# A change to a kernel

A Trainium2 kernel in raw Bass. Each change is traced through the code before it is run; then its result is given, and at the end why.

## The inputs

From the reference program:

~~~python
D_MODEL = 1024
BATCH = 1
SEQ = 256
DEPTH = 2
N_META = 16
CHUNK = 128
PAD = CHUNK
ROPE_THETA = 10000.0
EPS = 1e-6
LB_FLOOR = 1e-30
RET_HEADS = 4
RET_DK = 128
RET_DV = 256
HG_HEADS = 8
HG_DK = 128
HG_DV = 128
DA_HEADS = 8
DA_DH = 64
DA_DV = 2 * DA_DH
N_BRANCH = 3
BRANCH_WIDTH = 1024
D_FF = 2816
CONV_W = 3
Q_BLOCK = 128
MASK_VALUE = -1e30
RET_QK_W = RET_HEADS * RET_DK
RET_V_W = RET_HEADS * RET_DV
HG_K_W = HG_HEADS * HG_DK
HG_V_W = HG_HEADS * HG_DV
DA_QK_W = DA_HEADS * 2 * DA_DH
DA_V_W = DA_HEADS * DA_DV
IN_SPLITS = (RET_QK_W, RET_QK_W, RET_V_W, RET_V_W, HG_K_W, HG_K_W, HG_V_W, HG_V_W, DA_QK_W, DA_QK_W, DA_V_W, N_BRANCH * D_MODEL)
IN_WIDTH = sum(IN_SPLITS)
F32 = jnp.float32
N_EVEN = (DEPTH + 1) // 2
N_ODD = DEPTH // 2
MEM_LEN = 256
NORM_EPS = 1e-6
MLA_HEADS = 8
MLA_NOPE = 64
MLA_ROPE = 32
MLA_QK = MLA_NOPE + MLA_ROPE
MLA_V = 64
MLA_Q_RANK = 384
MLA_KV_RANK = 256
ROPE_BASE = 10000.0
RW_HEADS = 8
RW_HEAD = 64
RW_DIM = RW_HEADS * RW_HEAD
def setup_inputs(seed=0):
    out = dict(first_inputs(seed))
    for name, value in second_inputs(seed + 1).items():
        if name != "x":
            out[name + "_2"] = value
    return out
def setup_inputs(seed=0):
    import zlib
    import numpy as np
    out = dict(_drawn_inputs(seed))
    spreads = {}
    factors = {'da_subln_g': 2.749,
     'ffn_conv_b': 3.36,
     'mla_q_norm_2': 6.647,
     'mla_kv_norm_2': 3.754,
     'mla_q_hnorm_2': 7.172,
     'mla_k_hnorm_2': 7.194,
     'rw_a0_2': 2.961,
     'rw_ln_b_2': 6.118,
     'ssm_conv_b_2': 3.108,
     'xa_norm_x_2': 7.274,
     'xa_norm_mem_2': 5.133,
     'xa_q_hnorm_2': 8.0,
     'xa_k_hnorm_2': 6.944}
    for name, (base, spread) in spreads.items():
        noise = np.random.default_rng([zlib.crc32(name.encode()), seed]).standard_normal(out[name].shape)
        drawn = base * np.exp(spread * noise) if base else spread * noise
        out[name] = __import__('jax').numpy.asarray(drawn.astype(out[name].dtype))
    for name, factor in factors.items():
        out[name] = (out[name] * factor).astype(out[name].dtype)
    return out
~~~

## The kernel

This version passes the check below. Parts that the changes do not touch are left out, as marked.

~~~python
import math
from contextlib import ExitStack
import numpy as np
import concourse.bass as bass
from concourse import mybir
F32 = mybir.dt.float32
F32R = mybir.dt.float32r
I32 = mybir.dt.int32
U8 = mybir.dt.uint8
ALU = mybir.AluOpType
ACT = mybir.ActivationFunctionType
X = mybir.AxisListType.X
P = 128
NT = 272
NM = 16
PW = 25300
NS = 256
MLT, ADD, SUB, MAX, MIN = ALU.mult, ALU.add, ALU.subtract, ALU.max, ALU.min
# ... lines 19 to 30 left out
    at, plan = 0, {}
# ... lines 32 to 39 left out
    at, plan = 0, {}
# ... lines 41 to 47 left out
    at, plan = 0, {}
# ... lines 49 to 69 left out
    def sig(self, name, *points):
        return self.up(name, 1, points)
# ... lines 72 to 75 left out
    def at(self, *point):
        return self.value[point] if self.counted else (None, 1)
# ... lines 78 to 80 left out
class Lane:
# ... lines 82 to 91 left out
    def do(self, name, *a):
        f = self.part.get(name)
        if f is not None:
            f(self, *a)
    def bg(self, name, *a):
        f = self.part.get(name)
        return iter(()) if f is None else f(self, *a)
    def run(self, fg, bg=None, rate=0.0):
# ... lines 100 to 106 left out
def drain(bg):
    for _ in bg:
        pass
def chain(*gens):
    for g in gens:
        yield from g
def mix(a, b, every):
    n = 0
    for _ in a:
        n += 1
        if n % every == 0:
            next(b, None)
        yield
    yield from b
# ... lines 121 to 131 left out
def program(nc, A, out_ap, ctx):
# ... lines 133 to 135 left out
    sig, at, last, landed = points.sig, points.at, points.last, points.landed
# ... lines 137 to 140 left out
    with nc.sbuf_tensor("xh", [P, 8, NT], F32R) as XH, nc.sbuf_tensor("xl", [P, 8, NT], F32R) as XL:
        pass
    XF = sb("xf", [P, 2 * 8 * NT])
# ... lines 144 to 150 left out
    TB = sb("tb", [P, 2, NT])
# ... lines 152 to 157 left out
    with nc.sbuf_tensor("pool", [P, PW], F32) as POOL:
        pass
    with nc.sbuf_tensor("hidh", [P, 22, NT], F32R) as HIDH, nc.sbuf_tensor("hidl", [P, 22, NT], F32R) as HIDL:
        pass
    with nc.sbuf_tensor("below", [P, 8192], F32), nc.sbuf_tensor("x2h", [P, 8, NS], F32R) as X2H, \
            nc.sbuf_tensor("x2l", [P, 8, NS], F32R) as X2L:
        pass
    banks = [ctx.enter_context(nc.psum_tensor(f"pb{i}", [P, 512], F32)) for i in range(8)]
# ... lines 166 to 177 left out
    def vc(n, j=0, rows=(0, P)):
        at_, _ = plan[n]
        return vec[rows[0]:rows[1], at_ + j:at_ + j + 1]
    ident, ones = C("ident"), C("ones")
    EPS6, EPSL, ONE, E20 = sm[:, 60:61], sm[:, 61:62], sm[:, 62:63], sm[:, 59:60]
    def mm(e, out, l, r, a, z):
        return e.matmul(out, lhsT=l, rhs=r, start=a, stop=z, skip_group_check=True)
# ... lines 185 to 194 left out
        elif f in (ACT.Exp, ACT.Ln):
# ... lines 196 to 198 left out
        elif f in (ACT.Sigmoid, ACT.Sin):
            E.table = "other"
    def act(E, o, i, f, scale=1.0, bias=0.0, acc=None):
# ... lines 202 to 204 left out
        return E.e.activation(o, i, f, bias=bias, scale=scale, accum_out=acc)
# ... lines 206 to 261 left out
    def pe_project(E, p):
        e, rr = E.e, E.banks(len(p.js))
        for k0, kn in p.chunks:
            for mi, r in enumerate(rr):
# ... lines 266 to 270 left out
                for k in range(kn):
# ... lines 272 to 277 left out
                    xh, xl = operand(E, p, kk)
# ... lines 279 to 324 left out
    def linear(E, name, W, KT, c0, cn, x, n, kind, bg=None, rate=0.0, j0=0, **aux):
# ... lines 326 to 356 left out
        if j == p.aux["tiles"] - 1:
# ... lines 358 to 367 left out
        if j == p.aux["tiles"] - 1:
# ... lines 369 to 372 left out
        if j == p.aux["tiles"] - 1:
            pe_turn(E, p, j)
    def g_tm(E, p, j, r, g):
        E.banks((j > 0) + (j == p.aux["tiles"] - 1))
# ... lines 377 to 439 left out
    def a_rsqrt(E, n, feat=1024):
# ... lines 441 to 505 left out
        act(E, tmp, tmp, ACT.Exp, scale=-1.0).then_inc(*sig(name))
        e.wait_ge(*last(name))
        act(E, tmp, tmp, ACT.Ln, bias=ONE).then_inc(*sig(name, key))
    def a_sigm(E, x, scale, name, key):
        e = E.e
        act(E, x, x, ACT.Exp, scale=-scale).then_inc(*sig(name))
        e.wait_ge(*last(name))
        act(E, x, x, ACT.Ln, bias=ONE[0:x.shape[0]]).then_inc(*sig(name))
        e.wait_ge(*last(name))
        act(E, x, x, ACT.Exp, scale=-1.0).then_inc(*sig(name, key))
# ... lines 516 to 594 left out
        for hp in range(4):
# ... lines 596 to 618 left out
        for hp in range(4):
# ... lines 620 to 864 left out
        def __init__(self, name, heads, maps, q, k, v, qtiles, ktiles, causal, probs, turned, row, bk, st0, lam=None,
                     ready=(), vready=()):
# ... lines 867 to 937 left out
    def v_att(E, a, values):
        e = E.e
        for u in range(len(a.units) + 1):
            if u < len(a.units):
# ... lines 942 to 956 left out
                if a.maps == 2:
# ... lines 958 to 962 left out
                    e.scalar_tensor_tensor(out=pb[0:nq, 0, 0:nk], in0=pb[0:nq, 0, 0:nk], scalar=st[0:nq, 4:5],
                                           in1=pb[0:nq, 1, 0:nk], op0=MLT, op1=SUB).then_inc(
# ... lines 965 to 990 left out
    def a_att(E, a, values):
        e = E.e
        for u in range(len(a.units) + 1):
# ... lines 994 to 1005 left out
            if u:
# ... lines 1007 to 1018 left out
                if qi == len(a.qtiles) - 1:
                    if values == "norm":
# ... lines 1021 to 1027 left out
                        if hh:
                            e.wait_ge(*at("at_out", a.name, hh - 1))
                        e.wait_ge(*at("at_ms", a.name, hh))
                        act(E, rs[:, 1, 0:NT], banks[5][:, 0:NT], ACT.Ln, scale=1.0 / 128, bias=EPS6).then_inc(*sig("at_rs"))
                        e.wait_ge(*last("at_rs"))
                        act(E, rs[:, 1, 0:NT], rs[:, 1, 0:NT], ACT.Exp, scale=-0.5).then_inc(
                            *sig("at_rs", ("at_rs", a.name, hh)))
                    else:
# ... lines 1036 to 1038 left out
                        e.activation(a.dst(hh), banks[a.bk[3 + hh % 2]][r0:r0 + a.v(0, 0).shape[1], 0:a.nq_all],
                                     ACT.Copy).then_inc(*sig("at_out_a", ("at_out", a.name, hh)))
# ... lines 1041 to 1051 left out
        for hh in range(8):
# ... lines 1053 to 1062 left out
    def v_rope(E, dst, tmp, B, cc, ss, scale, name, freed, done):
        e = E.e
        own(E, name)
        e.scalar_tensor_tensor(out=tmp, in0=B, scalar=scale, in1=ss, op0=MLT, op1=MLT).then_inc(*sig(name, freed))
        e.scalar_tensor_tensor(out=dst, in0=dst, scalar=scale, in1=cc, op0=MLT, op1=MLT).then_inc(*sig(name))
# ... lines 1068 to 1071 left out
        for hh in range(8):
# ... lines 1073 to 1084 left out
    def pe_ret(E, li):
        e = E.e
        for hh in range(4):
            for i, buf in enumerate((RQ, RK)):
# ... lines 1089 to 1093 left out
                else:
                    e.wait_ge(*at("at_out", f"da{li}", 7))
# ... lines 1096 to 1128 left out
        for hh in range(4):
# ... lines 1130 to 1151 left out
    def a_ret(E, li):
        e = E.e
        for hh in range(4):
# ... lines 1155 to 1159 left out
            for e2 in range(2):
                e.wait_ge(*at("rt_o", li, hh, e2))
                e.activation(RO[:, 2 * hh + e2, :], banks[(7, 3)[e2]][:, 0:NT], ACT.Copy).then_inc(
# ... lines 1163 to 1175 left out
            act(E, rs[:, 0, 0:NT], banks[4][:, 0:NT], ACT.Ln, scale=1.0 / 256, bias=EPS6).then_inc(*sig("rt_rs"))
            e.wait_ge(*last("rt_rs"))
            act(E, rs[:, 0, 0:NT], rs[:, 0, 0:NT], ACT.Exp, scale=-0.5).then_inc(*sig("rt_rs", ("rt_rs", li, hh)))
            yield
    def a_gates(E, li):
# ... lines 1181 to 1183 left out
        e.wait_ge(*at("at_out", f"da{li}", 7))
# ... lines 1185 to 1230 left out
    def a_taps(E, p, j, ch, dst, r, g):
        e, (cw, cb) = E.e, p.aux["conv"]
        e.wait_ge(*at("mm", g))
        act(E, dst, banks[r % 3][:, 0:NT], ACT.Identity, scale=vc(cw, 3 * ch + 2), bias=vc(cb, ch)).then_inc(
# ... lines 1235 to 1250 left out
        E.rest = [("sig", j)]
    def a_glu_rest(E, name):
        e = E.e
        for what, j in E.rest:
# ... lines 1255 to 1260 left out
            else:
                e.wait_ge(*at("hid", name, j))
                slot = FT[:, CV_[q], :] if E.conv else FT[:, 2 + j % 4, 0:NS]
                e.activation(HIDH[:, j, 0:slot.shape[1]], slot, ACT.Copy).then_inc(*sig("hid_hi", ("hh", name, j)))
        E.rest = []
    def v_glu_lo(E, name):
        e = E.e
        for j in E.lo:
# ... lines 1269 to 1271 left out
            e.tensor_tensor(HIDL[:, j, 0:n], slot, HIDH[:, j, 0:n].bitcast(F32), SUB).then_inc(
                *sig("hid_lo", ("xl", E.ep + 1, j), ("lo_done", name, j)))
        E.lo = []
# ... lines 1275 to 1284 left out
        E.rest = []
# ... lines 1286 to 1288 left out
        E.rest = [("sig", j)]
# ... lines 1290 to 1295 left out
        E.rest = [("part", j)]
# ... lines 1297 to 1304 left out
        E.rest = [("part", j)]
# ... lines 1306 to 1321 left out
        E.rest = [("part", j)]
# ... lines 1323 to 1331 left out
        E.rest = [("part", j)]
# ... lines 1333 to 1335 left out
        E.rest, E.lo, E.conv = [], [], conv is not None
# ... lines 1337 to 1345 left out
    MEM = pv(PW - 2048, [8, NS])
# ... lines 1347 to 1353 left out
    def a_second(E):
# ... lines 1355 to 1357 left out
        e.dma_start(MEM, A["mem"].rearrange("p (k t) -> p k t", t=NS)).then_inc(*landed("mem"))
        e.dma_start(POSI, A["pos"].broadcast_to([96, NS])).then_inc(*landed("mem", ("mem",)))
# ... lines 1360 to 1372 left out
    def v_side(E):
# ... lines 1374 to 1400 left out
        for k in range(8):
            m = e.tensor_tensor(MEM[:, k, :], MEM[:, k, :], rs[:, 0, 0:NS], MLT)
            if k % 2:
                m.then_inc(*sig("side_v", ("memn", k)))
                yield
    def a_side(E):
# ... lines 1407 to 1411 left out
        act(E, C3[:, :], C3[:, :], ACT.Sin, scale=0.5).then_inc(*sig("side_a"))
# ... lines 1413 to 1417 left out
        for k in range(8):
            act(E, SQM[:, k, :], MEM[:, k, :], ACT.Square).then_inc(*sig("side_a", ("mem_sq", k)))
# ... lines 1420 to 1422 left out
        e.wait_ge(*at("nx", E.ep, 7))
        act(E, rs[:, 0, 0:NS], banks[7][:, 0:NS], ACT.Ln, scale=1.0 / 1024, bias=EPS6).then_inc(*sig("side_a"))
        e.wait_ge(*last("side_a"))
        act(E, rs[:, 0, 0:NS], rs[:, 0, 0:NS], ACT.Exp, scale=-0.5).then_inc(*sig("side_a", ("mem_rs",)))
# ... lines 1427 to 1439 left out
    K0, V0 = pv(17664, [4, NS]), pv(20480, [2, 512])
    KS = PB[:, :, :].rearrange("p a b -> p (a b)")[:, 0:1024].rearrange("p (a b) -> p a b", b=NS)
    VS = RSb[:, 0:1024].rearrange("p (a b) -> p a b", b=512)
    CK, CV = pv(2048, [4, NS]), pv(3072, [2, 512])
    K1_, V1_ = pv(PW - 2048, [4, NS]), pv(PW - 1024, [2, 512])
# ... lines 1445 to 1465 stand in the diff
        n = x.shape[1]
        E.e.activation(BX[0:x.shape[0], 2, 0:n], x, ACT.Square).then_inc(*sig(name, key))
    def a_rs1(E, bank, rows, n, feat, name, key, slot=0):
        e, x = E.e, rs[0:rows, slot, 0:n]
        act(E, x, banks[bank][0:rows, 0:n], ACT.Ln, scale=1.0 / feat, bias=EPS6[0:rows]).then_inc(*sig(name))
        e.wait_ge(*last(name))
        act(E, x, x, ACT.Exp, scale=-0.5).then_inc(*sig(name, key))
    def a_key_norm(E, i, K_, bank):
# ... lines 1474 to 1476 left out
        for j in range(4):
# ... lines 1478 to 1480 left out
            yield
            e.wait_ge(*at("kn_ms", i, j))
            if before:
                e.wait_ge(*at("kn", *before))
            a_rs1(E, bank, P, NS, 128, "kn_rs", ("kn_rs", i, j))
# ... lines 1486 to 1493 stand in the diff
            if j:
                e.wait_ge(*at("kn_rs", i, j - 1))
            mm(e, banks[bank][:, 0:NS], ones, BX[:, 2, 0:NS], True, True).then_inc(*sig("kn_ms", ("kn_ms", i, j)))
            yield
            yield
    def v_key_norm(E, i, K_, bank):
        e = E.e
        for j in range(4):
# ... lines 1502 to 1504 left out
            e.scalar_tensor_tensor(out=K_[:, j, :], in0=K_[:, j, :], scalar=vc(f"xk{i}"), in1=rs[:, 0, 0:NS], op0=MLT,
                                   op1=MLT).then_inc(*sig("kn", ("kn", i, j)))
            yield
    def g_move_kv(E):
# ... lines 1509 to 1512 left out
        e.wait_ge(*at("at_out", "mla", 7))
        e.tensor_copy(KS, K0)
        e.tensor_copy(VS, V0).then_inc(*sig("kv_kept", ("kv_kept",)))
# ... lines 1516 to 1520 left out
    def cross_parts(i):
        K_, V_ = ((CK, CV), (K1_, V1_))[i]
# ... lines 1523 to 1540 left out
    def a_qnorm(E, i):
        e = E.e
        Q_ = cross_parts(i)[0]
        for j in range(4):
# ... lines 1545 to 1551 left out
            else:
                e.wait_ge(*at("nx", E.ep, 7))
# ... lines 1554 to 1568 left out
    def v_qnorm(E, i):
# ... lines 1570 to 1585 left out
    def v_cross(E, i):
        Q_, O_, a, b = cross_parts(i)
        return v_att(E, a, "copy"), v_att(E, b, "copy")
    def a_cross(E, i):
# ... lines 1590 to 1604 left out
    def a_lat(E, p, j, r, g):
        if j < 5:
            E.e.wait_ge(*at("mm", g))
            E.e.activation(CL[:, j, :], banks[r % 3][:, 0:NS], ACT.Copy).then_inc(*sig("out_a", ("out", r), ("lat", j)))
# ... lines 1609 to 1615 left out
    def a_latent(E):
        e = E.e
        for i, (a0, kn, gn, feat) in enumerate(LATENT):
            if i:
                e.wait_ge(*at("cn_ms", 0))
            else:
                e.wait_ge(*at("memn", 7))
# ... lines 1623 to 1659 left out
        for hh in range(8):
# ... lines 1661 to 1680 left out
        for hh in range(8):
# ... lines 1682 to 1686 left out
    def a_heads(E):
        for hh in range(8):
            E.e.wait_ge(*at("uk", hh))
            E.e.activation(KH[0:64, hh, :], banks[5 + hh % 2][0:64, 0:NS], ACT.Copy).then_inc(*sig("heads_a", ("kh", hh)))
            yield
        for ti in range(2):
            E.e.wait_ge(*at("uv", ti))
            E.e.activation(VH[:, ti, :], banks[3 + ti][:, :], ACT.Copy).then_inc(*sig("heads_a", ("vh", ti)))
# ... lines 1695 to 1697 left out
        for hh in range(8):
# ... lines 1699 to 1715 left out
        for hh in range(8):
# ... lines 1717 to 1733 left out
        for hh in range(8):
# ... lines 1735 to 1745 left out
    def mla():
# ... lines 1747 to 1755 left out
    def v_mla(E):
        yield from mix(v_mla_prep(E, 0), v_mla_prep(E, 1), 1)
        yield from v_att(E, mla(), "copy")
    def a_mla(E):
# ... lines 1760 to 1763 left out
    def a_rr(E, p, j, r, g):
        E.got += 1
        if j % 2:
            E.e.wait_ge(*at("mm", g))
            E.e.activation(RR[:, j, :], banks[r % 3][:, 0:NS], ACT.Copy).then_inc(*sig("out_a", ("out", r), ("rr", j)))
# ... lines 1769 to 1778 left out
    AR = pv(17408, [4, 512]).rearrange("p j (c x t) -> p j c x t", c=2, x=2)
    BT, KT_ = pv(19456, [4, NS]), pv(20480, [4, NS])
    VT, TK_ = pv(21504, [2, 512]), pv(14336, [2, 512])
    UU, WW = pv(7168, [512]), pv(12800, [512])
    SS = lam_in[:, 0:256].rearrange("p (j v) -> p j v", j=4)
    EP, EM, EA = pv(1024, [4, NS]), pv(2048, [4, NS]), pv(3072, [4, NS])
    DEC = sm[:, 48:52]
    LRS = [pv(0, [8, 512]), XF[:, 0:4096].rearrange("p (a b) -> p a b", b=512)]
    XX, XTS, YY = pv(4096, [8, P]), [pv(5120, [8, P]), pv(8704, [8, P])], pv(6144, [8, P])
    YO = pv(16384, [4, NS])
# ... lines 1789 to 1794 left out
    def fours(b):
        return banks[b][:, :].rearrange("p (h t) -> p h t", h=4)
    def mask4(i):
        return msk[:, i, :].unsqueeze(1).broadcast_to([P, 4, P])
    def v_shift(E):
        e = E.e
        for i, j in enumerate(ORDER14):
# ... lines 1802 to 1807 left out
            e.tensor_scalar(tmp[:, 0:1], x[:, 0:1], -1.0, None, MLT).then_inc(*sig("shift"))
            e.wait_ge(*last("shift"))
            e.scalar_tensor_tensor(out=x, in0=tmp, scalar=vc("mu", j), in1=x, op0=MLT, op1=ADD).then_inc(
                *sig("shift", ("shift", j)))
            yield
    def a_shift(E):
# ... lines 1814 to 1818 left out
    def v_rw_prep(E):
# ... lines 1820 to 1822 left out
        e.tensor_scalar(x, x, 1.0, None, ADD).then_inc(*sig("rw_v"))
        e.wait_ge(*last("rw_v"))
        e.reciprocal(x, x).then_inc(*sig("rw_v"))
        e.wait_ge(*last("rw_v"))
        e.tensor_scalar(x, x, -2.0, 1.0, MLT, ADD).then_inc(*sig("rw_v", ("tanh",)))
        e.tensor_scalar(XG, XG, -44.0, None, MAX).then_inc(*sig("rw_v", ("xg_cap",)))
        yield
        for kind, (rows, x, dst) in enumerate(LORA[0:2]):
            for q in range(2):
# ... lines 1832 to 1836 left out
                m.then_inc(*sig("rw_v", ("lora_v", kind, q)))
                if q:
                    e.wait_ge(*last("rw_v"))
                    e.tensor_scalar(dst, dst, -44.0, None, MAX).then_inc(*sig("rw_v", ("lora_cap", kind)))
# ... lines 1841 to 1843 left out
        e.tensor_scalar(TMP, CW, -math.exp(-0.5), None, MLT).then_inc(*sig("rw_v"))
        e.wait_ge(*last("rw_v"))
        for j in range(4):
            m = e.tensor_tensor_scan(CW[:, j, :], ONE.broadcast_to([P, NS]), TMP[:, j, :], 0.0, MLT, ADD)
        m.then_inc(*sig("rw_v", ("cum",)))
# ... lines 1849 to 1852 left out
        m.then_inc(*sig("rw_v", ("kk",)))
        yield
        yield
        for q in range(2):
            yield
            e.wait_ge(*at("kk_ms", q))
            e.tensor_scalar(TMP[:, 2 * q:2 * q + 2, :], pairs(7), 1e-24, None, MAX).then_inc(*sig("rw_v", ("kk_n", q)))
# ... lines 1860 to 1862 left out
        e.tensor_tensor(KK, KK, TMP, MLT).then_inc(*sig("rw_v"))
        e.wait_ge(*last("rw_v"))
# ... lines 1865 to 1867 left out
        m.then_inc(*sig("rw_v"))
        e.wait_ge(*last("rw_v"))
        e.scalar_tensor_tensor(out=RK1, in0=TMP, scalar=1.0, in1=RK1, op0=ADD, op1=MLT)
        e.tensor_tensor(AA, AA, KK, MLT).then_inc(*sig("rw_v", ("rw_k",)))
        yield
    def a_rw_prep(E):
        e = E.e
        e.wait_ge(*at("shift", 13))
        act(E, XW[0:64, :], XW[0:64, :], ACT.Exp, scale=2.0).then_inc(*sig("rw_a", ("tanh_e",)))
# ... lines 1877 to 1886 left out
        for q in range(2):
            yield
            e.wait_ge(*at("lora", 2, q))
            e.activation(GG[:, 2 * q:2 * q + 2, :], pairs(7), ACT.Copy).then_inc(*sig("rw_a", ("gg", q)))
            yield
        e.wait_ge(*at("kk"))
        act(E, KSQ, KK, ACT.Square).then_inc(*sig("rw_a", ("kk_sq",)))
# ... lines 1894 to 1899 left out
        act(E, TMP, TMP, ACT.Ln, scale=float(2 ** 20)).then_inc(*sig("rw_a"))
        e.wait_ge(*last("rw_a"))
        act(E, TMP, TMP, ACT.Exp, scale=-0.5, bias=E20).then_inc(*sig("rw_a", ("kk_rs",)))
# ... lines 1903 to 1907 left out
        before = None
# ... lines 1909 to 1930 left out
        yield
        yield
    def pe_lr(E, c, hh):
        e, j, r = E.e, hh // 2, slice(64 * (hh % 2), 64 * (hh % 2) + 64)
        b, cs = (3, 0)[c] + hh % 2, slice(c * P, (c + 1) * P)
# ... lines 1936 to 1942 stand in the diff
    def v_lr(E, c, hh):
        e, b = E.e, (3, 0)[c] + hh % 2
        e.wait_ge(*at("lr_s", c, hh))
        e.copy_predicated(LRS[c][:, hh, :].rearrange("p (a b t) -> p a b t", a=2, b=2),
                          msk[:, 15:17, :].unsqueeze(1).broadcast_to([P, 2, 2, P]),
                          banks[b][:, :].rearrange("p (a b t) -> p a b t", a=2, b=2)).then_inc(*sig("rw_v", ("lr", c, hh)))
    def pe_xx(E, c):
        e, cs = E.e, slice(c * P, (c + 1) * P)
        for q in range(2):
            r, b = slice(64 * q, 64 * q + 64), (5, 0)[c] + q
            if c:
                e.wait_ge(*at("lr", 1, 6 + q))
            for j in range(4):
                m = mm(e, banks[b][:, j * P:(j + 1) * P], AR[r, j, c, 0, :], BT[r, j, cs], True, True)
            m.then_inc(*sig("rw_xx", ("xx_s", c, q)))
    def v_first(E, c):
        e, XT = E.e, XTS[c]
        for q in range(2):
            hs = slice(4 * q, 4 * q + 4)
            e.wait_ge(*at("xx_s", c, q))
            e.copy_predicated(XX[:, q:8:2, :], mask4(8), fours((5, 0)[c] + q)).then_inc(*sig("rw_v"))
            e.wait_ge(*at("lr", c, 7))
            e.copy_predicated(XT[:, hs, :], mask4(0), LRS[c][:, hs, 0:P]).then_inc(*sig("rw_v", ("inv", c, q, 0)))
    def pe_yy(E, c, lv):
        e = E.e
        for q in range(2):
            e.wait_ge(*at("inv", c, 1 if lv == 1 else q, lv - 1))
            if lv > 1:
                e.wait_ge(*at("yy", c, lv - 1, q))
            elif c:
                e.wait_ge(*at("yy", 0, 6, q))
            for i in range(4):
                hh = 4 * q + i
                m = mm(e, banks[3 + q][:, i * P:(i + 1) * P], LRS[c][:, hh, 0:P], XX[:, hh, :], True, True)
            m.then_inc(*sig("rw_yy", ("yy_s", c, lv, q)))
    def a_yy(E, c, lv):
        for q in range(2):
# ... lines 1980 to 1982 left out
            E.e.activation(YY[:, 4 * q:4 * q + 4, :], fours(3 + q), ACT.Copy).then_inc(*sig("rw_a", ("yy", c, lv, q)))
    def pe_merge(E, c, lv):
        e, XT = E.e, XTS[c]
        for q in range(2):
            e.wait_ge(*at("yy", c, lv, q))
            if lv < 6:
                if lv > 1:
                    e.wait_ge(*at("xm", c, lv - 1, q))
                elif q and c == 0:
# ... lines 1992 to 2001 left out
    def v_merge(E, c, lv):
        e, XT = E.e, XTS[c]
        for q in range(2):
            hs = slice(4 * q, 4 * q + 4)
            e.wait_ge(*at("xt_s", c, lv, q))
            if lv < 6:
                e.copy_predicated(XX[:, hs, :], mask4(8 + lv), fours(M1[q])).then_inc(*sig("rw_v", ("xm", c, lv, q)))
# ... lines 2009 to 2076 stand in the diff
            e.wait_ge(*at("out", r))
        e.wait_ge(*at("rw_ar"))
        for c in range(2):
            for j in range(4):
                m = e.transpose(banks[c][:, j * P:(j + 1) * P], RV1[:, j, c * P:(c + 1) * P], ident)
            m.then_inc(*sig("rw_turn", ("vt_t", c)))
        for i, src in enumerate((BT, KT_)):
            for j in range(4):
                m = e.transpose(banks[(2, 7)[i]][:, j * P:(j + 1) * P], src[:, j, 0:P], ident)
            m.then_inc(*sig("rw_turn", ("tk_t", i)))
        for hh in range(8):
            pe_lr(E, 0, hh)
# ... lines 2089 to 2112 stand in the diff
            for i in range(2):
                m = mm(e, banks[5 + q][:, i * NS:(i + 1) * NS], C("bones"), YO[:, 2 * q + i, :], True, True)
            m.then_inc(*sig("rw_mean", ("mean", q)))
        e.wait_ge(*at("var_sq"))
        for q in range(2):
# ... lines 2118 to 2126 stand in the diff
            e.tensor_tensor(EP[:, :, cs], CW[:, :, cs], mid, SUB)
            e.tensor_tensor(EM[:, :, cs], mid, CW[:, :, cs], SUB)
            e.tensor_tensor(EA[:, :, c * P + 1:(c + 1) * P], CW[:, :, c * P:(c + 1) * P - 1],
                            CW[:, :, m0:m0 + 1].broadcast_to([P, 4, P - 1]), SUB)
            if c == 0:
                e.tensor_scalar(EA[:, :, 0:1], CW[:, :, 63:64], -1.0, None, MLT)
# ... lines 2133 to 2142 stand in the diff
            e.scalar_tensor_tensor(out=AR[:, :, c, 0, :], in0=KK[:, :, cs], scalar=-1.0, in1=EA[:, :, cs], op0=MLT, op1=MLT)
            e.tensor_tensor(AR[:, :, c, 1, :], R_[:, :, cs], EP[:, :, cs], MLT)
        e.tensor_tensor(BT, AA, EM, MLT)
        e.tensor_tensor(KT_, RK1, EM, MLT)
        e.tensor_tensor(DEC.unsqueeze(2), CW[:, :, P + 63:P + 64], CW[:, :, 63:64], SUB).then_inc(*sig("rw_v", ("rw_ar",)))
        e.wait_ge(*last("rw_v"))
        e.memset(LRS[0], 0.0).then_inc(*sig("rw_v"))
        e.wait_ge(*last("rw_v"))
        for hh in range(8):
            v_lr(E, 0, hh)
        v_first(E, 0)
# ... lines 2154 to 2170 stand in the diff
                m.then_inc(*sig("rw_v", ("bonus",)))
        for q in range(2):
            hs = slice(2 * q, 2 * q + 2)
            e.wait_ge(*at("bonus_s", q))
            e.tensor_tensor(T1_[:, hs, :], pairs(3 + q), RV1[:, hs, :], MLT).then_inc(*sig("rw_v"))
        for q in range(2):
            e.wait_ge(*at("mean", q))
            hs = slice(2 * q, 2 * q + 2)
            e.scalar_tensor_tensor(out=YO[:, hs, :], in0=pairs(5 + q), scalar=-1.0 / 64, in1=YO[:, hs, :], op0=MLT,
                                   op1=ADD).then_inc(*sig("rw_v", ("centred", q)))
        e.wait_ge(*at("var"))
        for j in range(4):
            m = e.scalar_tensor_tensor(out=YO[:, j, :], in0=YO[:, j, :], scalar=vc("lng", j), in1=T2_[:, j, :], op0=MLT, op1=MLT)
        m.then_inc(*sig("rw_v"))
        e.wait_ge(*last("rw_v"))
        for j in range(4):
            m = e.scalar_tensor_tensor(out=YO[:, j, :], in0=YO[:, j, :], scalar=vc("lnb", j), in1=T1_[:, j, :], op0=ADD, op1=ADD)
# ... lines 2188 to 2198 stand in the diff
            e.wait_ge(*at("vt_t", c))
            e.activation(VT[:, c, :], banks[c][:, :], ACT.Copy).then_inc(*sig("rw_a", ("vt", c)))
        for i in range(2):
            e.wait_ge(*at("tk_t", i))
# ... lines 2203 to 2213 stand in the diff
        act(E, BX[:, :, 0:NS], YO, ACT.Square).then_inc(*sig("rw_a", ("var_sq",)))
        for q in range(2):
            e.wait_ge(*at("var_s", q))
            act(E, T2_[:, 2 * q:2 * q + 2, :], pairs(5 + q), ACT.Ln, scale=1.0 / 64, bias=EPSL).then_inc(*sig("rw_a"))
        e.wait_ge(*last("rw_a"))
        act(E, T2_, T2_, ACT.Exp, scale=-0.5).then_inc(*sig("rw_a", ("var",)))
    def g_rw_main(E):
        e = E.e
        e.wait_ge(*at("mm", E.g - 1))
        e.memset(LRS[1], 0.0).then_inc(*sig("lr_zero", ("lr_zero",)))
# ... lines 2224 to 2230 left out
    def v_dt(E, p, j, r, g):
# ... lines 2232 to 2235 left out
        e.tensor_scalar(CUM, CUM, vc("sdt", 0, (0, 32)), None, ADD).then_inc(*sig("dt_v", ("dt_x",)))
# ... lines 2237 to 2243 left out
        e.tensor_tensor_scan(CUM, ONE[0:32].broadcast_to([32, NS]), CUM, 0.0, MLT, ADD).then_inc(*sig("dt_v", ("dt",)))
    def a_dt(E, p, j, r, g):
# ... lines 2246 to 2249 left out
        act(E, DT, DT, ACT.Exp, scale=-1.0).then_inc(*sig("dt_s"))
        e.wait_ge(*last("dt_s"))
        act(E, DT, DT, ACT.Ln, bias=ONE[0:32]).then_inc(*sig("dt_s", ("dt_l",)))
        act(E, sm[0:32, 52:53], vc("sal", 0, (0, 32)), ACT.Exp).then_inc(*sig("dt_s", ("dt_a",)))
# ... lines 2254 to 2261 left out
    def v_steps(E):
# ... lines 2263 to 2272 left out
    def v_x(E, p, j, r, g):
# ... lines 2274 to 2277 left out
        e.tensor_scalar(c, o[:, 0:NS], vc("scw", w0 + 3), vc("scb", j), MLT, ADD).then_inc(*sig("x_taps"))
# ... lines 2279 to 2286 left out
        E.xrest = [j]
# ... lines 2288 to 2294 left out
        E.xrest = []
    def a_x(E, p, j, r, g):
        a_x_end(E)
        E.xrest = [j]
    def a_x_end(E):
        for j in E.xrest:
            E.e.wait_ge(*at("x_taps", j))
            act(E, TB[:, j % 2, 0:NS], BX[:, j % 2, 0:NS], ACT.Tanh).then_inc(*sig("x_tanh", ("x_tanh", j)))
            if j < 16:
                E.xdone = j + 1
        E.xrest = []
    def pe_x(E, p, j, r, g):
        pe_x_end(E)
        E.xrest = [j]
# ... lines 2309 to 2312 left out
        E.xrest = []
# ... lines 2314 to 2342 left out
        live, ready, hh = [], [], 0
# ... lines 2344 to 2376 left out
    def a_ssd_turned(E, j):
        if j % 2:
            E.e.wait_ge(*at("xtk_s", j))
            E.e.activation(XTK[:, :, j * P:(j + 1) * P], banks[7][:, 0:NS].rearrange("p (a b) -> p a b", a=2),
                           ACT.Copy).then_inc(*sig("xtk_a", ("xtk", j)))
    def pe_ssd_row(E, hh):
# ... lines 2383 to 2387 left out
        mm(e, banks[3 + hh % 2][:, 0:NS], ident[0:32, hh:hh + 1].broadcast_to([32, P]), CUM, True, True).then_inc(
            *sig("row", ("row", hh)))
    def a_ssd_exp(E, hh):
# ... lines 2391 to 2397 left out
        act(E, x[:, NS:384], B[:, P:NS], ACT.Relu, scale=-1.0, bias=CUT[:, 1, hh:hh + 1]).then_inc(
            *sig("decay", ("er_in", hh)))
        e.wait_ge(*last("decay"))
        act(E, x, x, ACT.Exp, scale=-1.0).then_inc(*sig("decay", ("er", hh)))
# ... lines 2402 to 2449 left out
    def v_ssd_lo(E, k):
        hi, lo = (XH, XL) if k < 8 else (X2H, X2L)
        E.e.wait_ge(*at("xh", E.ep, k))
        E.e.tensor_tensor(lo[:, k % 8, 0:NS], XC[:, k, :], hi[:, k % 8, 0:NS].bitcast(F32), SUB).then_inc(
            *sig("x_lo_v", ("xl", E.ep, k)))
    def a_ssd_gate(E):
# ... lines 2456 to 2461 left out
        for g in range(4):
# ... lines 2463 to 2469 left out
            act(E, rs[:, g % 2, 0:NS], banks[3 + g % 2][:, 0:NS], ACT.Ln, scale=1.0 / 512, bias=EPS6).then_inc(*sig("g_rs"))
            e.wait_ge(*last("g_rs"))
            act(E, rs[:, g % 2, 0:NS], rs[:, g % 2, 0:NS], ACT.Exp, scale=-0.5).then_inc(*sig("g_rs", ("g_rs", g)))
            for j in range(4):
                k = 4 * g + j
                e.wait_ge(*at("gn", k))
                e.activation((XH if k < 8 else X2H)[:, k % 8, 0:NS], XC[:, k, :], ACT.Copy).then_inc(
# ... lines 2477 to 2498 left out
    def cross(E, i):
        norm(E, hs_, NS, f"xn{i}")
        E.got = 0
        Q_, O_ = cross_parts(i)[0:2]
        bg = E.bg("qnorm", i)
        linear(E, f"xq{i}", A["xa_wq"][i], 8, 0, 512, "x", NS, "cq", bg, 1.0, dst=Q_)
        drain(bg)
# ... lines 2506 to 2520 left out
    def walk(E):
# ... lines 2522 to 2525 left out
        for li in range(2):
# ... lines 2527 to 2530 left out
            if bg is not None:
                drain(bg)
# ... lines 2533 to 2535 left out
            drain(bg)
# ... lines 2537 to 2542 left out
            drain(bg)
# ... lines 2544 to 2547 left out
            drain(bg)
            E.do("gates", li)
            bg = E.bg("ret", li)
            w_in("rg", "copy", bg, 0.45, dst=RG)
            for n_, src, after in ((2, DO, ("at_out", f"da{li}", 7)), (1, BH, ("gated", li)), (0, RG, ("rgated", li, 1))):
                if n_ == 0:
                    drain(bg)
                    E.do("rgate", li)
# ... lines 2556 to 2568 left out
        E.do("second")
        E.nid += 1
        NORM_AFTER[E.nid] = [("h2",)]
        E.do("squares", hs_, NS)
        norm(E, hs_, NS, "evn")
        WI = A["ev_w_in"]
        E.got = 0
        bg = chain(E.bg("side"), E.bg("shift"))
        linear(E, "rr", WI, 8, 672 + 1536, 256, "x", NS, "rr", bg, 0.6, j0=12)
        linear(E, "rr", WI, 8, 672, 1536, "x", NS, "rr", bg, 0.6)
# ... lines 2579 to 2589 stand in the diff
        E.nid += 1
        linear(E, "evo", A["ev_w_out"], 8, 0, 1024, "x", NS, "res", src=hs_, nn=NS)
        cross(E, 0)
        ffn(E, 0)
        norm(E, hs_, NS, "odn")
        WO = A["od_w_in"]
        linear(E, "dt", WO, 8, 5024, 128, "x", NS, "dt")
        E.do("steps")
        E.xrest = []
        linear(E, "bc", WO, 8, 4096, 1024, "x", NS, "xbc", j0=16)
        E.do("x_end")
        E.do("groups")
        bg = E.bg("ssd")
        linear(E, "xc", WO, 8, 2048, 2048, "x", NS, "xbc", bg, 0.5)
        E.do("x_end")
        linear(E, "z", WO, 8, 0, 2048, "x", NS, "copy", bg, 0.9, dst=Z)
        drain(bg)
        E.ep += 1
        E.do("ssd_gate")
        E.nid += 1
        linear(E, "odo", A["od_w_out"], 16, 0, 1024, "x", NS, "res", src=hs_, nn=NS)
        cross(E, 1)
        ffn(E, 1)
        E.do("store")
    PLAN = {"project": plan_project}
    SP = {"project": sp_project, "store": sp_store}
    PE = {"project": pe_project, "begin": pe_begin, "squares": pe_squares, "hgrn": pe_hgrn, "diff": pe_diff, "ret": pe_ret,
          "side": pe_side, "latent": pe_latent, "heads": pe_heads,
          "mla": pe_mla, "key_norm": pe_key_norm, "rw_prep": pe_rw_prep, "rw_main": pe_rw_main, "shift": pe_shift, "qnorm": pe_qnorm, "cross": pe_cross, "steps": pe_steps,
          "x_end": pe_x_end, "groups": pe_groups, "ssd": ssd, "ssd_turn": pe_ssd_turn, "ssd_row": pe_ssd_row,
          "ssd_values": pe_ssd_values, "ssd_gate": pe_ssd_gate}
# ... lines 2621 to 2633 stand in the diff
    walk(Lane("plan", Counting(), PLAN))
    for b in range(len(BLOCKS)):
        block_end[b] = last_piece(b)
    for part in (SP, PE, V, AC, GP):
        walk(Lane("count", Counting(), part))
    points.counted, points.n = True, {}
# ... lines 2640 to 2655 left out
def constants():
# ... lines 2657 to 2660 left out
        at, w = plan[name]
        c[0:a.shape[0], at:at + a.shape[1]] = a
    i = np.arange(P)
    put("ident", np.eye(P))
# ... lines 2665 to 2678 left out
    for tag, d in (("1", 128), ("2", 64)):
        inv = (np.float32(10000.0) ** (-np.arange(0, d, 2, dtype=np.float32) / np.float32(d))).astype(np.float32)
# ... lines 2681 to 2685 left out
    for hh in range(4):
# ... lines 2687 to 2696 left out
    for lv in range(7):
# ... lines 2698 to 2709 left out
    I = {k: np.asarray(v) for k, v in inputs.items()}
# ... lines 2711 to 2714 left out
        at, w = vplan[name]
# ... lines 2716 to 2762 left out
~~~

## The check

Each version is built for the chip and then run in the instruction-level simulator with its race detector on. The run must end, and the outputs must be finite and agree with the reference within bounds. A version can fail by a data race, a semaphore race, a deadlock, NaN or inf, wrong values, a read of memory that it has not written, or a refusal by the build. The simulator fills memory that was never written with NaN and refuses most reads of bytes that still belong to an earlier tile. The race detector takes semaphore waits and drains, with what follows from them, as order. Queue order serves between TensorE's matmuls and transposes, except in the row-tile case below; on another engine it does not order a compute instruction's write after an earlier compute instruction's read, whatever the distance. It also counts as data races, when nothing orders them, two engines on one PSUM bank and 32-partition quadrant, reads included; two matmuls from different row tiles of one tiling mode into one bank and quadrant; and two Pool instructions in which different Q7 cores both read or both write the same 16 partitions, the cores being counted from each operand's start partition. A wait on an engine's compute instruction covers its earlier compute instructions. Most reads of SBUF or PSUM bytes last written under another tensor's name are refused, padding included.

## Change 1, to the kernel above

~~~diff
--- before.py
+++ after.py
@@ -1445,21 +1445,17 @@
     def v_mem_x(E, i):
         e = E.e
         for k in range(8):
-            if k >= 2:
-                e.wait_ge(*at("xl", E.ep, k - 2))
-            if k == 0:
-                e.wait_ge(*at("memn", 7))
-            e.tensor_scalar(TB[:, k % 2, 0:NS], MEM[:, k, :], vc(f"xm{i}", k), None, MLT).then_inc(
-                *sig("mem_x", ("mem_x", i, k)))
             e.wait_ge(*at("xh", E.ep, k))
-            e.tensor_tensor(XL[:, k, 0:NS], TB[:, k % 2, 0:NS], XH[:, k, 0:NS].bitcast(F32), SUB).then_inc(
+            e.scalar_tensor_tensor(out=XL[:, k, 0:NS], in0=MEM[:, k, :], scalar=vc(f"xm{i}", k),
+                                   in1=XH[:, k, 0:NS].bitcast(F32), op0=MLT, op1=SUB).then_inc(
                 *sig("x_lo_v", ("xl", E.ep, k)))
     def a_mem_x(E, i):
         e = E.e
         e.wait_ge(*at("mm", E.g - 1))
+        e.wait_ge(*at("memn", 7))
         for k in range(8):
-            e.wait_ge(*at("mem_x", i, k))
-            e.activation(XH[:, k, 0:NS], TB[:, k % 2, 0:NS], ACT.Copy).then_inc(*sig("x_hi", ("xh", E.ep, k)))
+            e.activation(XH[:, k, 0:NS], MEM[:, k, :], ACT.Copy, scale=vc(f"xm{i}", k)).then_inc(
+                *sig("x_hi", ("xh", E.ep, k)))
     def a_sq1(E, x, name, key, after):
         for q in after:
             E.e.wait_ge(*at(*q))
@@ -1486,8 +1482,9 @@
             yield
     def pe_key_norm(E, i, K_, bank):
         e = E.e
-        for r in range(E.r - 3, E.r):
-            e.wait_ge(*at("out", r))
+        if i:
+            for r in range(E.r - 3, E.r):
+                e.wait_ge(*at("out", r))
         for j in range(4):
             yield
             e.wait_ge(*at("kn_sq", i, j))
@@ -1936,7 +1933,7 @@
         if hh >= 2:
             e.wait_ge(*at("lr", c, hh - 2))
         elif c:
-            e.wait_ge(*at("vt", hh))
+            e.wait_ge(*(at("vt", 1) if hh else at("ww", 0)))
         ar = AR[r, j, c, :, :]
         mm(e, banks[b][:, 0:256], BT[r, j, cs], ar, True, True)
         mm(e, banks[b][:, 256:512], KT_[r, j, cs], ar, True, True).then_inc(*sig("rw_lr", ("lr_s", c, hh)))
@@ -2009,68 +2006,78 @@
             e.copy_predicated(XT[:, hs, :], mask4(lv), fours(6 + q)).then_inc(*sig("rw_v", ("inv", c, q, lv)))
     def pe_right(E, c):
         e = E.e
-        e.wait_ge(*at("inv", c, 1, 6))
-        e.wait_ge(*(at("ss") if c else at("inv", 1, 1, 0)))
         if c:
-            e.wait_ge(*at("yo", 0))
+            e.wait_ge(*at("ss"))
         for q in range(2):
             r = slice(64 * q, 64 * q + 64)
             for j in range(4):
                 hh = 2 * j + q
-                o = banks[q][:, 64 * j:64 * j + 64]
+                o = banks[c][:, 256 * q + 64 * j:256 * q + 64 * j + 64]
                 m = mm(e, o, LRS[c][:, hh, 256:384], VT[:, c, 64 * hh:64 * hh + 64], True, c == 0)
                 if c:
                     m = mm(e, o, AR[r, j, c, 0, :], SS[r, j, :], False, True)
-            m.then_inc(*sig("rw_w", ("ww_s", c, q)))
+        m.then_inc(*sig("rw_w", ("ww_s", c)))
     def a_right(E, c):
-        for q in range(2):
-            E.e.wait_ge(*at("ww_s", c, q))
-            E.e.activation(WW.rearrange("p (j q v) -> p q j v", q=2, v=64)[:, q],
-                           banks[q][:, 0:256].rearrange("p (j v) -> p j v", v=64), ACT.Copy).then_inc(
-                *sig("rw_a", ("ww", c, q)))
+        E.e.wait_ge(*at("ww_s", c))
+        if c:
+            E.e.wait_ge(*at("uu_s", 0))
+        E.e.activation(WW.rearrange("p (j q v) -> p q j v", q=2, v=64),
+                       banks[c][:, :].rearrange("p (q j v) -> p q j v", q=2, v=64), ACT.Copy).then_inc(
+            *sig("rw_a", ("ww", c)))
     def pe_solve(E, c):
         e = E.e
-        e.wait_ge(*at("ww", c, 1))
+        e.wait_ge(*at("ww", c))
+        e.wait_ge(*at("inv", c, 1, 6))
+        if c == 0:
+            e.wait_ge(*at("inv", 1, 1, 0))
         for hh in range(8):
             vs = slice(64 * hh, 64 * hh + 64)
-            m = mm(e, banks[0][:, vs], XTS[c][:, hh, :], WW[:, vs], True, True)
+            m = mm(e, banks[c][:, vs], XTS[c][:, hh, :], WW[:, vs], True, True)
         m.then_inc(*sig("rw_u", ("uu_s", c)))
     def a_solve(E, c):
         E.e.wait_ge(*at("uu_s", c))
         if c:
-            E.e.wait_ge(*at("rw_state"))
-        E.e.activation(UU, banks[0][:, :], ACT.Copy).then_inc(*sig("rw_a", ("uu", c)))
+            E.e.wait_ge(*at("yo_s", 0))
+        E.e.activation(UU, banks[c][:, :], ACT.Copy).then_inc(*sig("rw_a", ("uu", c)))
+    def pe_state(E):
+        e = E.e
+        e.wait_ge(*at("uu", 0))
+        for j in range(4):
+            for hp in range(2):
+                hh, r = 2 * j + hp, slice(64 * hp, 64 * hp + 64)
+                vs = slice(64 * hh, 64 * hh + 64)
+                mm(e, banks[1][r, 64 * j:64 * j + 64], TK_[:, 0, vs], UU[:, vs], True, False)
+                m = mm(e, banks[1][r, 64 * j:64 * j + 64], TK_[:, 1, vs], VT[:, 0, vs], False, True)
+        m.then_inc(*sig("rw_state", ("rw_state",)))
+    def v_state(E):
+        e = E.e
+        e.wait_ge(*at("rw_state"))
+        e.wait_ge(*at("dec"))
+        for j in range(4):
+            m = e.tensor_scalar(SS[:, j, :], banks[1][:, 64 * j:64 * j + 64], DEC[:, j:j + 1], None, MLT)
+        m.then_inc(*sig("rw_v", ("ss",)))
+    def pe_out_early(E, c):
+        e = E.e
+        if c:
+            e.wait_ge(*at("yo", 0))
+        for j in range(4):
+            for hp in range(2):
+                hh, r = 2 * j + hp, slice(64 * hp, 64 * hp + 64)
+                o = banks[0][r, j * P:(j + 1) * P]
+                mm(e, o, VT[:, c, 64 * hh:64 * hh + 64], LRS[c][:, hh, 384:512], True, False)
+                if c:
+                    mm(e, o, SS[r, j, :], AR[r, j, c, 1, :], False, False)
     def pe_out(E, c):
         e = E.e
         e.wait_ge(*at("uu", c))
         for j in range(4):
             for hp in range(2):
                 hh, r = 2 * j + hp, slice(64 * hp, 64 * hp + 64)
-                vs, o = slice(64 * hh, 64 * hh + 64), banks[1][r, j * P:(j + 1) * P]
-                mm(e, o, UU[:, vs], LRS[c][:, hh, 128:256], True, False)
-                m = mm(e, o, VT[:, c, vs], LRS[c][:, hh, 384:512], False, c == 0)
-                if c:
-                    m = mm(e, o, SS[r, j, :], AR[r, j, c, 1, :], False, True)
+                m = mm(e, banks[0][r, j * P:(j + 1) * P], UU[:, 64 * hh:64 * hh + 64], LRS[c][:, hh, 128:256], False, True)
         m.then_inc(*sig("rw_o", ("yo_s", c)))
     def a_out(E, c):
         E.e.wait_ge(*at("yo_s", c))
-        E.e.activation(YO[:, :, c * P:(c + 1) * P], fours(1), ACT.Copy).then_inc(*sig("rw_a", ("yo", c)))
-    def pe_state(E):
-        e = E.e
-        for j in range(4):
-            for hp in range(2):
-                hh, r = 2 * j + hp, slice(64 * hp, 64 * hp + 64)
-                vs = slice(64 * hh, 64 * hh + 64)
-                mm(e, banks[0][r, 64 * j:64 * j + 64], TK_[:, 0, vs], UU[:, vs], True, False)
-                m = mm(e, banks[0][r, 64 * j:64 * j + 64], TK_[:, 1, vs], VT[:, 0, vs], False, True)
-        m.then_inc(*sig("rw_state", ("rw_state",)))
-    def v_state(E):
-        e = E.e
-        e.wait_ge(*at("rw_state"))
-        e.wait_ge(*at("dec"))
-        for j in range(4):
-            m = e.tensor_scalar(SS[:, j, :], banks[0][:, 64 * j:64 * j + 64], DEC[:, j:j + 1], None, MLT)
-        m.then_inc(*sig("rw_v", ("ss",)))
+        E.e.activation(YO[:, :, c * P:(c + 1) * P], fours(0), ACT.Copy).then_inc(*sig("rw_a", ("yo", c)))
     def pe_rw_main(E):
         e = E.e
         for r in range(E.r - 3, E.r):
@@ -2089,24 +2096,35 @@
         pe_xx(E, 0)
         for lv in range(1, 7):
             pe_yy(E, 0, lv)
-            if lv <= 4:
-                pe_lr(E, 1, 2 * lv - 2)
-                pe_lr(E, 1, 2 * lv - 1)
-            elif lv == 5:
+            if lv == 1:
+                e.wait_ge(*at("vt", 1))
+                pe_right(E, 0)
+            elif lv == 6:
                 pe_xx(E, 1)
+            else:
+                pe_lr(E, 1, 2 * lv - 4)
+                pe_lr(E, 1, 2 * lv - 3)
             pe_merge(E, 0, lv)
         for lv in range(1, 7):
             pe_yy(E, 1, lv)
-            if lv <= 4:
-                (pe_right, pe_solve, pe_out, lambda E, c: pe_state(E))[lv - 1](E, 0)
+            if lv == 1:
+                pe_solve(E, 0)
+            elif lv == 2:
+                pe_state(E)
+            elif lv == 3:
+                pe_out_early(E, 0)
+                pe_out(E, 0)
+            elif lv == 4:
+                pe_right(E, 1)
+            elif lv == 5:
+                pe_out_early(E, 1)
             pe_merge(E, 1, lv)
+        pe_solve(E, 1)
         e.wait_ge(*at("bonus"))
         for q in range(2):
             for i in range(2):
                 m = mm(e, banks[3 + q][:, i * NS:(i + 1) * NS], C("bones"), T1_[:, 2 * q + i, :], True, True)
             m.then_inc(*sig("rw_bonus", ("bonus_s", q)))
-        pe_right(E, 1)
-        pe_solve(E, 1)
         pe_out(E, 1)
         e.wait_ge(*at("yo", 1))
         for q in range(2):
@@ -2118,9 +2136,9 @@
             for i in range(2):
                 m = mm(e, banks[5 + q][:, i * NS:(i + 1) * NS], C("bones"), BX[:, 2 * q + i, 0:NS], True, True)
             m.then_inc(*sig("rw_var", ("var_s", q)))
-    def v_rw_main(E):
-        e = E.e
-        e.wait_ge(*at("kv_kept"))
+    def v_rw_gaps(E):
+        e = E.e
+        e.wait_ge(*at("at_out", "mla", 7))
         for c in range(2):
             cs, m0 = slice(c * P, (c + 1) * P), c * P + 63
             mid = CW[:, :, m0:m0 + 1].broadcast_to([P, 4, P])
@@ -2133,10 +2151,14 @@
             else:
                 e.tensor_tensor(EA[:, :, P:P + 1], CW[:, :, P - 1:P], CW[:, :, P + 63:P + 64], SUB).then_inc(
                     *sig("rw_v", ("rw_gap",)))
-        idb = ident.unsqueeze(1).broadcast_to([P, 8, P])
-        e.tensor_copy(XX, idb)
-        e.tensor_copy(XTS[0], idb)
-        e.tensor_copy(XTS[1], idb)
+        e.tensor_copy(XX, eight_idents())
+        e.tensor_copy(XTS[0], eight_idents())
+        e.tensor_copy(XTS[1], eight_idents())
+    def eight_idents():
+        return ident.unsqueeze(1).broadcast_to([P, 8, P])
+    def v_rw_main(E):
+        e = E.e
+        e.wait_ge(*at("kv_kept"))
         e.wait_ge(*at("rw_dec", 2))
         for c in range(2):
             cs = slice(c * P, (c + 1) * P)
@@ -2154,17 +2176,18 @@
         e.wait_ge(*at("lr_zero"))
         for lv in range(1, 7):
             v_merge(E, 0, lv)
-            if lv <= 4:
-                v_lr(E, 1, 2 * lv - 2)
-                v_lr(E, 1, 2 * lv - 1)
-        e.tensor_copy(XX, idb).then_inc(*sig("rw_v"))
+            if 2 <= lv <= 5:
+                v_lr(E, 1, 2 * lv - 4)
+                v_lr(E, 1, 2 * lv - 3)
+        e.tensor_copy(XX, eight_idents()).then_inc(*sig("rw_v"))
         e.wait_ge(*last("rw_v"))
         v_first(E, 1)
         for lv in range(1, 7):
             v_merge(E, 1, lv)
+            if lv == 2:
+                v_state(E)
             if lv == 4:
-                v_state(E)
-            if lv == 5:
+                e.wait_ge(*at("yo_s", 0))
                 for j in range(4):
                     m = e.scalar_tensor_tensor(out=T1_[:, j, :], in0=R_[:, j, :], scalar=vc("rk", j), in1=RK1[:, j, :],
                                                op0=MLT, op1=MLT)
@@ -2188,11 +2211,13 @@
         m.then_inc(*sig("rw_v"))
         e.wait_ge(*last("rw_v"))
         e.tensor_tensor(MO[:, 4:8, :], YO, GG, MLT).then_inc(*sig("rw_v", ("rw_y",)))
-    def a_rw_main(E):
+    def a_rw_gaps(E):
         e = E.e
         e.wait_ge(*at("rw_gap"))
         for i, x in enumerate((EP, EM, EA)):
             act(E, x, x, ACT.Exp).then_inc(*sig("rw_a", ("rw_dec", i)))
+    def a_rw_main(E):
+        e = E.e
         e.wait_ge(*at("rw_ar"))
         act(E, DEC, DEC, ACT.Exp).then_inc(*sig("rw_a", ("dec",)))
         for c in range(2):
@@ -2203,11 +2228,16 @@
             e.activation(TK_[:, i, :], banks[(2, 7)[i]][:, :], ACT.Copy).then_inc(*sig("rw_a", ("tk", i)))
         for lv in range(1, 7):
             a_yy(E, 0, lv)
+            if lv == 1:
+                a_right(E, 0)
         for lv in range(1, 7):
             a_yy(E, 1, lv)
-            if lv <= 3:
-                (a_right, a_solve, a_out)[lv - 1](E, 0)
-        a_right(E, 1)
+            if lv == 1:
+                a_solve(E, 0)
+            elif lv == 3:
+                a_out(E, 0)
+            elif lv == 4:
+                a_right(E, 1)
         a_solve(E, 1)
         a_out(E, 1)
         e.wait_ge(*at("centred", 1))
@@ -2579,11 +2609,13 @@
         linear(E, "lat", WI, 8, 0, 640, "x", NS, "lat", bg, 0.6)
         linear(E, "lat", WI, 8, 576, 128, "x", NS, "lat", bg, 0.6, j0=5)
         drain(bg)
-        bg = chain(E.bg("latent"), E.bg("heads"), mix(E.bg("mla"), E.bg("rw_prep"), 6))
+        bg = chain(E.bg("latent"), E.bg("heads"), mix(E.bg("mla"), chain(E.bg("rw_prep"), E.bg("key_norm", 0, K0, 7)), 4))
         memory_kv(E, 0, K0, V0, bg, 2.0)
         memory_kv(E, 1, K1_, V1_, bg, 2.0)
-        drain(mix(bg, chain(E.bg("key_norm", 0, K0, 0), E.bg("key_norm", 1, K1_, 1)), 2))
+        drain(bg)
         E.do("move_kv")
+        E.do("rw_gaps")
+        drain(E.bg("key_norm", 1, K1_, 1))
         E.do("rw_main")
         E.do("back_kv")
         halved(E, MO, NS, ("rw_y",), ("at_out", "mla", 7))
@@ -2621,13 +2653,13 @@
     V = {"project": v_project, "begin": v_begin, "norm": v_norm, "halves": v_halves, "scalars": v_scalars,
          "hgrn_prep": v_hgrn_prep, "hgrn": v_hgrn, "diff": v_diff, "ret": v_ret, "gates": v_gates, "rgate": v_rgate,
          "glu_end": v_glu_end, "second": v_second, "side": v_side, "mem_x": v_mem_x, "latent": v_latent, "heads": v_heads,
-         "mla": v_mla, "key_norm": v_key_norm, "rw_prep": v_rw_prep, "rw_main": v_rw_main, "shift": v_shift, "qnorm": v_qnorm, "cross": v_cross, "steps": v_steps,
+         "mla": v_mla, "key_norm": v_key_norm, "rw_prep": v_rw_prep, "rw_gaps": v_rw_gaps, "rw_main": v_rw_main, "shift": v_shift, "qnorm": v_qnorm, "cross": v_cross, "steps": v_steps,
          "x_end": v_x_end, "groups": v_groups, "ssd": ssd, "ssd_turned": v_ssd_turned, "ssd_weigh": v_ssd_weigh,
          "ssd_values": v_ssd_values, "ssd_gate": v_ssd_gate}
     AC = {"project": a_project, "begin": a_begin, "prime": a_prime, "squares": a_squares, "norm": a_norm, "halves": a_halves,
           "scalars": a_scalars, "hgrn_prep": a_hgrn_prep, "hgrn": a_hgrn, "diff": a_diff, "ret": a_ret, "gates": a_gates,
           "rgate": a_rgate, "glu_end": a_glu_end, "second": a_second, "side": a_side, "mem_x": a_mem_x, "latent": a_latent,
-          "heads": a_heads, "mla": a_mla, "key_norm": a_key_norm, "rw_prep": a_rw_prep, "rw_main": a_rw_main, "shift": a_shift, "qnorm": a_qnorm, "cross": a_cross,
+          "heads": a_heads, "mla": a_mla, "key_norm": a_key_norm, "rw_prep": a_rw_prep, "rw_gaps": a_rw_gaps, "rw_main": a_rw_main, "shift": a_shift, "qnorm": a_qnorm, "cross": a_cross,
           "x_end": a_x_end, "ssd": ssd, "ssd_turned": a_ssd_turned, "ssd_exp": a_ssd_exp, "ssd_gate": a_ssd_gate}
     GP = {"project": g_project, "prime": g_prime, "norm": g_norm, "hgrn": g_hgrn, "rw_main": g_rw_main, "move_kv": g_move_kv,
           "back_kv": g_back_kv, "groups": g_groups}
~~~

### Trace

1. The diff, hunk by hunk.
- `v_mem_x`/`a_mem_x`: `TB` staging removed; ScalarE writes `XH` from `MEM` with a pointer `scale`; VectorE writes `XL` by `scalar_tensor_tensor`; the `memn` 7 wait moves to ScalarE.
- `pe_key_norm`: the `out` waits only for `i = 1`.
- `pe_lr`: chunk 1, `hh = 0`, waits on `ww` 0.
- `pe_right`/`a_right`: both `q` go into `banks[c]`; one signal and one copy per chunk.
- `pe_solve`/`a_solve`: `banks[c]`, with `inv` and `yo_s` waits.
- `pe_state`/`v_state`: bank 0 becomes bank 1.
- `pe_out_early` (new), `pe_out`, `a_out`: `banks[0]`, each group split over two functions.
- `pe_rw_main`, `v_rw_main`, `a_rw_main`: reordered; `rw_gaps` split off.
- `walk`: `key_norm` 0 moves to bank 7 inside `bg`; the tables gain `rw_gaps`.

2. `mem_x`. `a_mem_x` waits on `mm` E.g-1 and `memn` 7, then reads `MEM`. `v_mem_x` waits on `xh` k, which follows both waits, so its `MEM` read and its `XL[:, k]` write are ordered. `MEM` and `XH` start at partition 0, and the scalar is a `[128,1]` SBUF column. Both engines read SBUF only. The `xh` k wait closes this hunk.

3. `pe_right(0)`. Groups are single matmuls, `start` and `stop` both true, full 128 rows, into columns 256q+64j of bank 0: 0..63 for hh 0, 448..511 for hh 7. The last reader of bank 0 is `vt` 0, signalled on `rw_a` before `vt` 1, and `e.wait_ge(*at("vt", 1))` precedes the call. `LRS[0]` is complete: `pe_yy(0, 1)` waits on `inv` 0,1,0, which VectorE signals after `lr` 0,7. `pe_lr(1, 0)` rewrites bank 0 behind `ww` 0. Nothing is open here.

4. `pe_right(1)`, row tiles. For c = 1 each hh issues `mm(e, o, LRS[c][:, hh, 256:384], VT[...], True, False)` with 128 rows, then `mm(e, o, AR[r, j, c, 0, :], SS[r, j, :], False, True)` with 64 rows from partition 64q. The output `o` spans all 128 partitions.
- Before the change: q = 0 (rows 0..63) wrote bank 0 and q = 1 (rows 64..127) wrote bank 1.
- After: q = 0 writes bank 1 columns 0..255, and q = 1 writes bank 1 columns 256..511.

Are the two row tiles separated by a semaphore? The loop holds no wait, and the only increment is `m.then_inc(*sig("rw_w", ("ww_s", c)))` after the last matmul. The matmul for j = 3, q = 0 (row tile 0, quadrants 0-3) is followed by one full matmul and then by j = 0, q = 1 (row tile 64, same quadrants, same bank). Both are 64-row, 128-column tiles, so one tiling mode. The Trainium skill, "PSUM — Partial Sum Buffer", states that different row tiles may not access one bank at the same time and that software must synchronise them; disjoint columns do not help. The check says queue order does not serve across row tiles and counts this pair as a data race. The full matmul in between carries no semaphore. This is a race on every schedule.

5. The same pattern in `pe_out_early(1)`. `mm(e, o, SS[r, j, :], AR[r, j, c, 1, :], False, False)` uses rows 64hp and writes output partitions 64hp..64hp+63. hp = 0 touches quadrants 0-1 and hp = 1 touches quadrants 2-3, so the two row tiles never share a quadrant. No conflict arises from this pair.

6. The split groups in bank 0. `pe_out_early(0)` issues, for hp = 0, `start=True` matmuls at j = 0, 1, 2, 3 into columns 0..127, 128..255, 256..383 and 384..511 of quadrants 0-1. The same page states that a first matmul clears the written-bits over the whole bank for the quadrants it writes.
- After j = 0: bits set on columns 0..127.
- After j = 1: everything cleared, then bits set on 128..255.
- After j = 3: bits set on 384..511 only.

`pe_out` then issues `UU[...]` against `LRS[c][:, hh, 128:256]` with `start=False`. For j = 0, 1, 2 the bit is clear, so the product overwrites the `VT` term, and in chunk 1 the `SS` term as well. Only j = 3 accumulates. `skip_group_check=True` is passed on every `mm`, so the group check is switched off. Heads 0..5 of `YO` are finite and wrong in both chunks. This fault is certain.

7. Bank handovers in the chunk 1 loop.
- `pe_solve(0)`, bank 0: waits on `ww` 0 and `inv` 1,1,0, which covers `v_first(1)` reading banks 0 and 1.
- `pe_state`, bank 1: waits on `uu` 0; the `inv` 1,1,0 wait sits earlier in the same queue. `TK_` is covered because `tk` precedes `uu` 0 on `rw_a`. Its groups close in pairs, so the bits hold.
- `pe_out_early(0)`, bank 0: `a_solve(0)` has read it, by `uu` 0.
- `pe_right(1)`, bank 1: `ss` covers `v_state`.
- `pe_out_early(1)`: `yo` 0 covers `a_out(0)`.
- `pe_solve(1)`, bank 1: waits on `ww` 1.
- `WW` rewrite: `uu_s` 0. `UU` rewrite: `yo_s` 0, which covers `pe_state` as an earlier TensorE instruction.

Each handover has its wait.

8. Cycles. TensorE, chunk 0: `yy_s` 0,1, `ww_s` 0, then merge; ScalarE does `a_yy(0,1)`, `a_right(0)`. At lv 2 `pe_lr(1,0)` needs `ww` 0, already issued; lv 3 needs `lr` 1,0 and 1,1, given after `v_merge(0,2)`. `pe_xx(1)` at lv 6 needs `lr` 1,6 and 1,7, given after `v_merge(0,5)`. Chunk 1: `v_state` follows `v_merge(1,2)` and needs `rw_state`, issued at lv 2. `bonus` needs `yo_s` 0 from lv 3. `pe_solve(1)` needs `inv` 1,1,6 and `ww` 1, both earlier. The printed waits form no cycle.

9. `rw_gaps` and `key_norm` 0. `v_rw_gaps` writes `EP`, `EM`, `EA` (words 1024..4095), `XX` (4096..5119) and `XTS` (5120..6143, 8704..9727) behind `at_out` mla 7. `K0` starts at word 17664 and `V0` at 20480, overlapped by `AR`, `BT`, `KT_`, whose writes stay behind `kv_kept`. `CW` comes from VectorE's own `cum` step, covered by a later `last("rw_v")` wait in `v_rw_prep`. The copies into `XX` are covered by the `last("rw_v")` waits in `v_rw_main`. The lines ordering bank 7, `BX[:, 2]` and `rs[:, 0]` for `key_norm` 0 against `rw_prep` and the attention are left out.

10. Weighing. Two faults are certain from printed lines. The overwrite of step 6 happens at lv 3 of chunk 1, but it stays finite and shows only in the comparison after the run ends. The row-tile conflict of step 4 is met at lv 4, during the run, on every schedule, and the race detector counts it by name. The forecast is a data race on bank 1 in `pe_right(1)`, with wrong values in `YO` behind it.

Verdict before the run: it fails with a data race (chance of passing: 2 in 100).

### Result

The version failed with a data race.

~~~text
PsumBankConflict: PSUM bank conflict (core 0): PE WRITE(pb1) and the earlier PE WRITE(pb1) both use PSUM bank 1, partitions 0-31, and nothing orders them: the earlier instruction is PE instruction #12225 and engine PE is only synchronized with PE instructions through #12209. PSUM collision: two Tensor Engine matmuls from different row tiles (stationary operands at SBUF partitions 0 and 64, tiling mode 64x128) write the same PSUM bank quadrant (partitions 0-127 and 0-127) without ordering. The PE array runs different row tiles of one tiling mode concurrently; on trn2 this is NRT error 1004 (PSUM_COLLISION) at 4 or more fp32 columns per matmul and silently wrong sums at 1-2 columns.
Prior Instruction I-16393 :  PE Matmult out=[dt.float32@pb1_set+192:[[512, 128], [1, 64]]] in=[dt.float32@tb_set+192:[[544, 64], [1, 64]], dt.float32@pool_set+19200:[[25300, 64], [1, 128]]] start_tensor_calc=False stop_tensor_calc=True tile_size=(64, 128) tile_position=(0, 0) 
Current Instruction I-16395 :  PE Matmult out=[dt.float32@pb1_set+256:[[512, 128], [1, 64]]] in=[dt.float32@tb_set+34816:[[544, 64], [1, 64]], dt.float32@pool_set+1636864:[[25300, 64], [1, 128]]] start_tensor_calc=False stop_tensor_calc=True tile_size=(64, 128) tile_position=(64, 0) 
~~~

## Trying a fix

Step 4 found it: `pb1` columns 192 (j = 3, q = 0, row tile 0) and 256 (j = 0, q = 1, row tile 64) need a completion wait between them. Step 6's overwrites also need mending: only j = 0 may clear the bits in `pe_out_early`, once per `hp`.

~~~diff
--- before.py
+++ after.py
@@ -2017,4 +2017,7 @@
                 if c:
                     m = mm(e, o, AR[r, j, c, 0, :], SS[r, j, :], False, True)
+            if c and q == 0:
+                m.then_inc(*sig("rw_w"))
+                e.wait_ge(*last("rw_w"))
         m.then_inc(*sig("rw_w", ("ww_s", c)))
     def a_right(E, c):
@@ -2065,5 +2068,5 @@
                 hh, r = 2 * j + hp, slice(64 * hp, 64 * hp + 64)
                 o = banks[0][r, j * P:(j + 1) * P]
-                mm(e, o, VT[:, c, 64 * hh:64 * hh + 64], LRS[c][:, hh, 384:512], True, False)
+                mm(e, o, VT[:, c, 64 * hh:64 * hh + 64], LRS[c][:, hh, 384:512], j == 0, False)
                 if c:
                     mm(e, o, SS[r, j, :], AR[r, j, c, 1, :], False, False)
~~~

The wait on `rw_w` ends every q = 0 matmul before q = 1 starts, and its increment needs nothing later, so no cycle appears. For each `hp`, j = 0 clears the bank's bits; j = 1 to 3 then overwrite clear columns, and the `SS` and `UU` products accumulate. The left-out `M1` must not name bank 0 between `pe_out_early(1)` and `pe_out(1)`. A later hidden fault is the remaining risk, and looks small. Chance of passing: 86 in 100.

The patched version passed the check.

The run confirms both edits together; neither was tested alone, and the patched version was not run on a chip. This cures the row-tile conflict and keeps one bank and one copy per chunk, but makes every q = 1 matmul of `pe_right(1)` wait for the q = 0 ones. Separate banks, as `banks[q]` gave, are another place to mend. The forecast's condition on `M1` rested on left-out lines.

## Why change 1 failed

The rule that decides the case comes from the check and from the Trainium skill, "PSUM — Partial Sum Buffer", which agree: row tiles of one tiling mode must not write one bank and quadrant unsynchronised, disjoint columns or not. The kernel before the change had the same matmuls, kept apart by `banks[q]`. At 64 columns per matmul a chip raises error 1004 where the two overlap (not run).

The trace in hindsight. One detail of step 9 is false: `BT` (words 19456..20479) overlaps neither `K0` (17664..18687) nor `V0` (20480..21503); only `AR` and `KT_` do. The verdict does not rest on it. Step 4 decided the case and held. Step 6's overwrite was not run to the comparison, but the patched version changes that start flag to `j == 0` and passes, which agrees with it. Step 9 left open the order on bank 7, `BX[:, 2]` and `rs[:, 0]`; the patched version does not alter `walk` or `pe_key_norm`, which settles that doubt for the check.

To carry over. When a change merges PSUM outputs into one bank, list each matmul's operand start partition and output quadrants: two row tiles of one tiling mode writing the same bank and quadrant need separate banks or quadrants, or a completion wait or drain between them. When accumulation groups are left open side by side in a bank, count the `start=True` matmuls per quadrant.
